# A change to a kernel

A Trainium2 kernel in raw Bass. Each change is traced through the code before it is run; then its result is given, and at the end why.

## The inputs

From the reference program:

~~~python
D_MODEL = 1024
BATCH = 1
SEQ = 512
DEPTH = 2
GRID_W = 64
CTX_LEN = 256
MIX_W = D_MODEL
DA_HEAD_DIM = 64
DA_W = MIX_W // 2
DA_HEADS = DA_W // (2 * DA_HEAD_DIM)
FN_W = MIX_W - DA_W
FN_GROUPS = 4
FN_GW = FN_W // FN_GROUPS
Q_BLOCK = 128
ROPE_THETA = 10000.0
ROPE_AXIS_DIM = DA_HEAD_DIM // 2
HY_FILTER_EMB = 33
HY_FILTER_HIDDEN = 64
HY_DECAY_TARGET = 1e-2
HY_FAST_DECAY = 0.3
HY_SLOW_DECAY = 1.5
FFN_HIDDEN = ((8 * D_MODEL // 3 + 127) // 128) * 128
N_MOD = 6
LN_EPS = 1e-5
F32 = jnp.float32
N_MIXERS = 2
N_HEADS = 8
HEAD_DIM = D_MODEL // N_HEADS
CHUNK = 64
N_GROUPS = 4
EXPERTS_PER_GROUP = 8
N_EXPERTS = N_GROUPS * EXPERTS_PER_GROUP
TOP_K = 2
D_EXPERT = D_MODEL // 2
MOE_BLOCK = 128
EPS = 1e-6
_drawn_inputs = setup_inputs
def setup_inputs(seed=0):
    out = dict(first_inputs(seed))
    for name, value in second_inputs(seed + 1).items():
        if name != "x":
            out[name + "_2"] = value
    return out
def setup_inputs(seed=0):
    import zlib
    import numpy as np
    out = dict(_drawn_inputs(seed))
    spreads = {}
    factors = {'ffn_conv_b': 3.782,
     'da_lam_q2': 2.94,
     'da_subln_g': 8.0,
     'hy_conv_b': 3.182,
     'hy_f_b1': 3.11,
     'hy_f_freq': 4.501,
     'ctx_2': 3.297,
     'c_ctx_2': 4.459,
     'onorm_a_2': 3.862}
    for name, (base, spread) in spreads.items():
        noise = np.random.default_rng([zlib.crc32(name.encode()), seed]).standard_normal(out[name].shape)
        drawn = base * np.exp(spread * noise) if base else spread * noise
        out[name] = jnp.asarray(drawn.astype(out[name].dtype))
    for name, factor in factors.items():
        out[name] = (out[name] * factor).astype(out[name].dtype)
    return out
~~~

## The kernel

This version passes the check below. Parts that the changes do not touch are left out, as marked.

~~~python
import math
from contextlib import ExitStack
import numpy as np
import concourse.bass as bass
from concourse import mybir
F32 = mybir.dt.float32
F32R = mybir.dt.float32r
I32 = mybir.dt.int32
U32 = mybir.dt.uint32
ALU = mybir.AluOpType
ACT = mybir.ActivationFunctionType
AX = mybir.AxisListType
ds = bass.ds
P = 128
D = 1024
KD = D // P
T = 512
# ... lines 18 to 24 left out
DHEADS = 8
NT = T // P
NTC = TC // P
NTA = NT + NTC
KEYS = TC + T
# ... lines 30 to 120 left out
class Core:
# ... lines 122 to 128 left out
        self.ps = stack.enter_context(nc.psum_tensor("psum", [P, 8, 512], F32))
# ... lines 130 to 188 left out
    def load_slab(self, sp, n):
        if n >= SLOTS:
            sp.wait_ge(self.slab_out[n % SLOTS], n // SLOTS)
        for (off, dims), src in self.slabs[n][0]:
            sp.dma_start(self.view(RING0 + (n % SLOTS) * SLOT + off, *dims), src)\
# ... lines 194 to 210 left out
class Stage:
# ... lines 212 to 217 left out
    def sync(self, sp): pass
# ... lines 219 to 224 left out
    def wait(self, act):
        act.wait_ge(self.loaded, self.base + 16)
# ... lines 227 to 315 left out
class Norm(Stage):
# ... lines 317 to 321 left out
        self.after, self.next, self.beside = after, None, None
# ... lines 323 to 409 left out
    def scalar(self, act):
# ... lines 411 to 425 left out
        for k in range(KD):
            act.wait_ge(self.dve, self.dve_inv + k + 1)
            v = self.dst[:, k, :]
            if self.shift is None:
                ins = act.activation(v, v, ACT.Copy, scale=self.scale(k))
# ... lines 431 to 440 left out
def high(c, act, out, v):
    return act.activation(c.rounded(out), v, ACT.Copy)
# ... lines 443 to 572 left out
class Opening(Stage):
# ... lines 574 to 610 left out
    def sync(self, sp):
        c, d = self.c, self.c.d
        x = d["x_t"].rearrange("(k p) t -> p k t", p=P)
        for i in range(4):
            sp.dma_start(c.x[:, 2 * i:2 * i + 2, :], x[:, 2 * i:2 * i + 2, :]).then_inc(self.x_in[i], 16)
        sp.dma_start(c.hc, d["ctx_t"].rearrange("(k p) t -> p k t", p=P)).then_inc(self.hc_in, 16)
# ... lines 617 to 690 left out
class AttentionIn(Stage):
    BESIDE = [2, 5, 8, 12, 14, 17, 19, 20]
    def __init__(self, core, side):
# ... lines 694 to 703 left out
        self.table, self.table0 = core.shared("table_in", 16)
# ... lines 705 to 767 left out
    def scalar(self, act):
        c = self.c
        act.dma_start(c.view(A_ROPE, 2 * T), c.d["rope"]).then_inc(self.table, 16)
# ... lines 771 to 779 left out
    def vector(self, dve):
        c = self.c
        cos, sin = c.view(A_ROPE, T), c.view(A_ROPE + T, T)
        dve.wait_ge(self.table, self.table0 + 16)
# ... lines 784 to 813 left out
class Attention(Stage):
# ... lines 815 to 845 left out
        cols = ((slice(512, KEYS), slice(0, 512)), (slice(0, KEYS - 512), slice(KEYS - 512, KEYS)))[half][wide]
# ... lines 847 to 864 left out
    def keep_out(self, act, i):
        act.wait_ge(self.out, i + 1)
        act.activation(self.raw[:, i, :], self.c.ps[:, 7, 256:256 + P], ACT.Copy).then_inc(self.kept, 1)
        act.wait_ge(self.kept, i + 1)
        act.activation(self.c.view(A_TMP, P), self.raw[:, i, :], ACT.Square, accum_out=self.ms[:, i:i + 1])
    def exponentials(self, act, i):
# ... lines 871 to 873 left out
        for half in range(2):
            act.activation(self.e(i, half), self.score(i, half), ACT.Exp, bias=self.nms[:, i % 2, half:half + 1],
# ... lines 876 to 920 left out
    def scalar(self, act):
# ... lines 922 to 925 left out
        act.activation(self.lame, c.ps[:, 7, 0:2], ACT.Exp).then_inc(self.lam_exp, 1)
        self.exponentials(act, 0)
        pt = c.view(A_PT, NTA, T)
        for i in range(self.TILES):
# ... lines 930 to 936 left out
            act.activation(pt[:, 0:4, cols], c.ps[:, 6, :].rearrange("p (k n) -> p k n", k=4), ACT.Copy)
            act.activation(pt[:, 4:6, cols], c.ps[:, 7, 0:256].rearrange("p (k n) -> p k n", k=2), ACT.Copy)
# ... lines 939 to 1522 left out
    def open_units(self, act):
        self.c.arrived(act, self.n[0])
        self.parts.open_high(act, self.unit(0), self.unit(1))
    def tensor(self, pe):
        c = self.c
        for j, m in enumerate(self.order):
            if j >= 8:
                pe.wait_ge(self.free, self.free0 + j - 7)
            if j == 0:
                zero, one = self.parts.first_two(pe, (c.ps[:, 0, :], c.ps[:, 1, :]), (self.unit(0), self.unit(1)))
                zero.then_inc(self.full, 1)
                one.then_inc(self.full, 1)
            elif j > 1:
                self.parts.product(pe, c.ps[:, j % 8, :], j, self.unit(j)).then_inc(self.full, 1)
            if j % 4 == 3:
                c.used(pe.drain(), self.n[j // 4])
    def scalar(self, act):
        c = self.c
        self.parts.make_high(act, 2, self.unit(2), None, 0)
        for j in range(UNITS, 24):
            if j % 4 == 0:
                c.arrived(act, self.n[j // 4])
            self.parts.make_high(act, j, self.unit(j), self.full, self.full0 + j - UNITS + 1)
    def vector(self, dve):
        c = self.c
        rows = T // GRID_W
        for j in range(2, UNITS):
            self.parts.make_low(dve, j, self.unit(j))
        for j in range(24):
            m = j % 8
            ps = c.ps[:, j % 8, :]
            u, y = c.view(B_U + T * m, T), c.view(B_Y + T * m, T)
            if j + UNITS < 24:
                self.parts.make_low(dve, j + UNITS, self.unit(j + UNITS))
            dve.wait_ge(self.full, self.full0 + j + 1)
            if j < 8:
                dve.tensor_copy(u, ps).then_inc(self.free, 1)
                continue
            dve.drain()
            if j >= 16:
                dve.tensor_tensor(y, y, ps, ALU.mult).then_inc(self.free, 1)
                continue
            dve.tensor_tensor(u, u, ps, ALU.mult).then_inc(self.free, 1)
            dve.drain()
            dve.tensor_scalar(y, u, c.par("conv_b1", m), None, ALU.mult)
            for tap, name in ((-1, "conv_b0"), (1, "conv_b2")):
                dve.drain()
                if m < 4:
                    uv = u.rearrange("p (r g) -> p r g", r=rows)
                    yv = y.rearrange("p (r g) -> p r g", r=rows)
                    src = uv[:, :, 0:GRID_W - 1] if tap < 0 else uv[:, :, 1:GRID_W]
                    dst = yv[:, :, 1:GRID_W] if tap < 0 else yv[:, :, 0:GRID_W - 1]
                else:
                    src = u[:, 0:T - GRID_W] if tap < 0 else u[:, GRID_W:T]
                    dst = y[:, GRID_W:T] if tap < 0 else y[:, 0:T - GRID_W]
                dve.scalar_tensor_tensor(out=dst, in0=src, scalar=c.par(name, m), in1=dst,
                                         op0=ALU.mult, op1=ALU.add)
G_MASK = W0
MASKS = 13 * HALF
G_GATE = G_MASK + MASKS
G_G, G_BETA, G_GC = G_GATE, G_GATE + 96, G_GATE + 192
G_T1, G_T2 = G_GATE + 288, G_GATE + 384
G_ROW = G_GATE + 480
G_KZ = G_GATE + 512
G_QSQ = G_KZ + KEYS
G_QK = G_QSQ + T
G_Q = G_QK + T
G_K = G_Q + T
G_V = G_K + KEYS
G_KT = G_V + KEYS
G_VT = G_KT + KEYS
G_COL = G_VT + KEYS
G_S = G_COL + 160
G_O = G_S + 2 * 4 * P
G_OSQ = G_O + T
G_LANE = G_OSQ + T
COMPACT = NTA * HALF
L_T, L_A, L_L, L_X, L_TTC = (COMPACT * i for i in range(5))
L_TT, L_KBG, L_M = (5 * COMPACT + KEYS * i for i in range(3))
L_QD = L_M + KEYS
# ... lines 1603 to 1609 stand in the diff
    def __init__(self, core):
        self.c = core
        self.n = core.slab(k_slab(core.d["w_in_a_2"][0], 4 * D, 4 * D + 32))
        self.rows, self.rows0 = core.shared("table_in", 64)
        (self.full, self.sigmoid, self.shifted, self.soft, self.gate, self.turned) = (
            core.sem("gate_" + n) for n in ("full", "sigmoid", "shifted", "soft", "gate", "turned"))
        self.rowed, self.rowed0 = core.shared("route_rowed", 1)
        v = core.view
        self.g, self.beta, self.gcum = v(G_G, NTA, 16), v(G_BETA, NTA, 16), v(G_GC, NTA, 16)
        self.t1, self.t2 = v(G_T1, NTA, 16), v(G_T2, NTA, 16)
        self.alog, self.dt = v(G_ROW, 16), v(G_ROW + 16, 16)
        self.kept = v(G_LANE + LANE, KEYS)
        self.ba = core.ps[:, 2, 0:32 * NTA].rearrange("p (t n) -> p t n", n=32)
    def fetch(self, act):
        c, d = self.c, self.c.d
        act.dma_start(self.alog, d["a_log_a_2"].rearrange("a b c -> (a b c)").partition_broadcast(P)).then_inc(self.rows, 16)
        act.dma_start(self.dt, d["dt_bias_a_2"].rearrange("a b c -> (a b c)").partition_broadcast(P)).then_inc(self.rows, 16)
        act.dma_start(c.view(G_MASK, MASKS), d["masks"]).then_inc(self.rows, 16)
    def tile(self, pe, k, ctx):
        c = self.c
        src, bank, n = (c.hc, 1, TC) if ctx else (c.h, 0, T)
        pe.matmul(c.ps[0:32, bank, 0:n], c.slot(self.n, KD, 32)[:, k, :], src[:, k, :],
                  start=(k == 0), stop=(k == KD - 1)).then_inc(self.full, 1)
    def keep_rows(self, dve):
        dve.wait_ge(self.full, 2 * KD)
        dve.tensor_copy(self.kept[0:32, :], self.c.pair(0, KEYS)[0:32, :]).then_inc(self.rowed, 1)
    def turn(self, pe):
        c = self.c
        pe.wait_ge(self.rowed, self.rowed0 + 1)
        for t in range(NTA):
            at = T + P * t if t < NTC else P * (t - NTC)
            ins = pe.transpose(c.ps[:, 2, 32 * t:32 * t + 32], self.kept[0:32, at:at + P], c.const("ident")[0:32, 0:32])
        ins.then_inc(self.turned, 1)
    def row(self, v):
        return v.unsqueeze(1).to_broadcast([P, NTA, 16])
    def shift(self, dve):
        dve.wait_ge(self.rows, self.rows0 + 48)
        dve.wait_ge(self.turned, 1)
        dve.tensor_tensor(self.t1, self.ba[:, :, 16:32], self.row(self.dt), ALU.add).then_inc(self.shifted, 1)
    def rates(self, act):
        act.wait_ge(self.rows, self.rows0 + 48)
        act.activation(self.alog, self.alog, ACT.Exp)
        act.wait_ge(self.shifted, 1)
        act.activation(self.t2, self.t1, ACT.Abs)
        act.drain()
        act.activation(self.t2, self.t2, ACT.Exp, scale=-1.0)
        act.drain()
        act.activation(self.t2, self.t2, ACT.Ln, bias=self.c.eps(2)).then_inc(self.soft, 1)
        act.activation(self.beta, self.ba[:, :, 0:16], ACT.Sigmoid).then_inc(self.sigmoid, 1)
    def decay(self, dve):
        dve.wait_ge(self.soft, 1)
        dve.scalar_tensor_tensor(out=self.t1, in0=self.t1, scalar=0.0, in1=self.t2, op0=ALU.max, op1=ALU.add)
        dve.drain()
        dve.tensor_tensor(self.t1, self.t1, self.row(self.alog), ALU.mult)
        dve.drain()
        dve.tensor_scalar(self.g, self.t1, -1.0, None, ALU.mult).then_inc(self.gate, 1)
    def sum(self, pe):
        pe.wait_ge(self.gate, 1)
        pe.matmul(self.c.ps[:, 3, 0:96], self.c.const("cum_f"), self.c.view(G_G, 96), start=True, stop=True)
        pe.matmul(self.c.ps[:, 3, 96:192], self.c.const("cum_b"), self.c.view(G_G, 96), start=True, stop=True)\
            .then_inc(self.turned, 1)
    def keep_sums(self, dve):
        dve.wait_ge(self.sigmoid, 1)
        dve.wait_ge(self.turned, 2)
        for b in range(2):
            dve.tensor_copy(self.gcum[:, :, 8 * b:8 * b + 8],
                            self.c.ps[:, 3, 96 * b:96 * b + 96].rearrange("p (t n) -> p t n", n=16)[:, :, 8 * b:8 * b + 8])
class DeltaIn(Stage):
    def __init__(self, core, layer, context, gates, heads):
        super().__init__(core)
        self.layer, self.context, self.gates, self.heads = layer, context, gates, heads
        self.summed, self.summed0 = core.shared("norm_pe", 2)
        self.squared, self.squared0 = core.shared("norm_act", 2 * KD + 2)
        self.normed, self.normed0 = core.shared("norm_dve", 2 * KD + 4)
        self.tiles, self.tiles0 = core.shared("x_tile", 2 * KD)
        self.root_x, self.root_c = core.view(G_LANE + 768 * KD, T), core.view(G_LANE + 768 * KD + T, TC)
    def few(self, root, i):
        return self.square(0, i == 1)[:, 0:root.shape[1] // 32]
    def square(self, k, ctx):
        return self.c.view(G_LANE + (512 * KD + 256 * k if ctx else 512 * k), TC if ctx else T)
    def tensor(self, pe):
# ... lines 1691 to 1693 left out
                pe.wait_ge(self.squared, self.squared0 + KD * i + k + 1)
                ins = pe.matmul(c.ps[:, 2 + i, 0:(T, TC)[i]], c.const("one_over_d"), self.square(k, i == 1),
                                start=(k == 0), stop=(k == KD - 1))
            ins.then_inc(self.summed, 1)
        c.arrived(pe, self.gates.n)
        for k in range(KD):
            pe.wait_ge(self.tiles, self.tiles0 + k + 1)
            self.gates.tile(pe, k, False)
        self.heads.project(pe, 0, 0, range(KD))
        for k in range(KD):
            pe.wait_ge(self.tiles, self.tiles0 + KD + k + 1)
            self.gates.tile(pe, k, True)
        c.used(pe.drain(), self.gates.n)
    def scalar(self, act):
        c, heads = self.c, self.heads
        self.gates.fetch(act)
        for k in range(KD):
            act.activation(self.square(k, False), c.x[:, k, :], ACT.Square).then_inc(self.squared, 1)
        self.context.wait(act)
        for k in range(KD):
            act.activation(self.square(k, True), c.hc[:, k, :], ACT.Square).then_inc(self.squared, 1)
        for i, root in enumerate((self.root_x, self.root_c)):
            act.wait_ge(self.normed, self.normed0 + i + 1)
            act.activation(self.few(root, i), fine(root), ACT.Sqrt, bias=c.eps(1)).then_inc(self.squared, 1)
        for part in range(4):
            heads.weight_high(act, 0, part)
        for k in range(KD):
            act.wait_ge(self.normed, self.normed0 + k + 4)
            v = c.h[:, k, :]
            act.activation(v, v, ACT.Identity, scale=c.ada(self.layer, 1, k), bias=c.ada(self.layer, 0, k))\
                .then_inc(self.tiles, 1)
            act.wait_ge(self.tiles, self.tiles0 + k + 1)
            heads.lift(act, k, False)
        for k in range(KD):
            act.wait_ge(self.normed, self.normed0 + KD + k + 5)
            v = c.hc[:, k, :]
            act.activation(v, v, ACT.Identity, scale=c.ada(self.layer, 7, k), bias=c.ada(self.layer, 6, k))\
                .then_inc(self.tiles, 1)
            act.wait_ge(self.tiles, self.tiles0 + KD + k + 1)
            heads.lift(act, k, True)
    def vector(self, dve):
        c, heads, full = self.c, self.heads, self.gates.full
        def normed(i, root, src, dst):
            dve.wait_ge(self.squared, self.squared0 + 2 * KD + i + 1)
            few = self.few(root, i)
            dve.reciprocal(few, few)
            dve.drain()
            spread(dve, root, few)
            dve.drain().then_inc(self.normed, 1)
            for k in range(KD + 2):
                if k < KD:
                    dve.tensor_tensor(dst[:, k, :], src[:, k, :], root, ALU.mult).then_inc(self.normed, 1)
                if k >= 2:
                    dve.wait_ge(full, KD * i + k - 1)
                    heads.lower(dve, k - 2, i == 1)
        for i, root in enumerate((self.root_x, self.root_c)):
            dve.wait_ge(self.summed, self.summed0 + i + 1)
            dve.transpose(root, c.ps[:, 2 + i, 0:root.shape[1]])
            dve.drain().then_inc(self.normed, 1)
        normed(0, self.root_x, c.x, c.h)
        normed(1, self.root_c, c.hc, c.hc)
        self.gates.keep_rows(dve)
class DeltaHeads(Stage):
    PER = {"slab": 64, "full": 6, "centre": 5, "conv": 5, "silu": 6, "coef": 1, "nk": 1, "rows": 32,
           "osq": 1, "ofull": 1, "oturn": 1, "ostd": 1, "weighed": 1, "mixed": 1, "values_out": 1, "keys_out": 1, "qk": 1,
           "tri": 2, "cross": 2, "side": 1, "scored": 1, "a": 12, "a_in": 10, "a_out": 14, "x": 12,
           "upd": 12, "z": 10, "r": 10, "vn": 12, "vn_out": 13, "vnd": 10, "su": 10, "s": 10, "o": 1,
           "begun": 4, "grew": 5, "osum": 1}
    COUNTED = {"gram": ("begun", (1,)), "qkp": ("begun", (2,)), "turned": ("begun", (3, 4)),
               "flat": ("grew", (1, 3)), "grown": ("grew", (2, 4)), "eg": ("grew", (5,))}
    def __init__(self, core, gates):
        super().__init__(core)
        self.gates = gates
        self.s = {n: core.sem("dn_" + n) for n in self.PER}
        for n, (kept, _) in self.COUNTED.items():
            self.s[n] = self.s[kept]
        self.cols = core.sem("dn_cols")
        v = core.view
        self.q, self.k, self.v = v(G_Q, T), v(G_K, KEYS), v(G_V, KEYS)
        self.kt, self.vt = v(G_KT, NTA, P), v(G_VT, NTA, P)
# ... lines 1774 to 1780 stand in the diff
        self.order = [[0, 1, 2, 3, 4, 5], [1, 0, 5, 4, 3, 2]]
        self.o, self.o_sq = v(G_O, T), v(G_OSQ, T)
        core.mix = v(G_MIX, KD, T)
        self.before = len(core.slabs)
        slots = [RING0 + SLOT * ((self.before + i) % SLOTS) for i in range(SLOTS)]
        self.slab_high = v(slots[1], 4, KD, P)
        self.src = {False: (v(slots[2], KD, T), core.h, T), True: (v(slots[3] + KD * TC, KD, TC), core.hc, TC)}
        self.raised, self.raised0 = core.shared("parts_raised", 2 * KD)
        self.cut, self.cut0 = core.shared("parts_cut", 2 * KD)
        self.made, self.made0 = core.shared("parts_high", 4 * DHEADS)
        self.low, self.low0 = core.shared("parts_low", 4 * DHEADS)
    def weight_high(self, act, h, n):
        part = self.PARTS[n]
        self.wait(act, h, "slab", 64)
        high(self.c, act, self.slab_high[:, part], self.slab_dst()[:, part]).then_inc(self.made, 1)
    def lift(self, act, k, ctx):
        x_high, x, _ = self.src[ctx]
        high(self.c, act, x_high[:, k, :], x[:, k, :]).then_inc(self.raised, 1)
    def lower(self, dve, k, ctx):
        x_high, x, _ = self.src[ctx]
        dve.wait_ge(self.raised, self.raised0 + (KD if ctx else 0) + k + 1)
        low(self.c, dve, x[:, k, :], x_high[:, k, :]).then_inc(self.cut, 1)
    def weights_low(self, pool, h):
        for n, part in enumerate(self.PARTS):
            pool.wait_ge(self.made, 4 * h + (self.made0 + n + 1))
            low(self.c, pool, self.slab_dst()[:, part], self.slab_high[:, part]).then_inc(self.low, 1)
    def gpsimd(self, pool):
        for h in range(DHEADS):
            if h == 0:
                self.weights_low(pool, 0)
            self.halve_decays(pool, h)
            self.pool_head(pool, h)
            if h + 1 < DHEADS:
                self.weights_low(pool, h + 1)
        self.add_q(pool, DHEADS - 1)
        self.weigh_o(pool, DHEADS - 1)
    def halve_decays(self, pool, h):
        for l in range(2):
            m = self.lane(l, L_M, NTA, P)
            tri = self.c.const(("cum_f", "cum_b")[l]).unsqueeze(1).to_broadcast([P, NTA, P])
            self.wait(pool, h, "flat", l + 1)
            pool.tensor_tensor(m, m, tri, ALU.mult).then_inc(self.s["tri"], 1)
    def pool_head(self, pool, h):
        if h:
            self.add_q(pool, h - 1)
            self.wait(pool, h - 1, "o", 1)
            self.wait(pool, h - 1, "s", 10)
        self.wait(pool, h, "grown", 2)
        for l in range(2):
            end = P - 1 if l == 0 else 0
            pool.tensor_copy(self.gl[:, l, :], self.lane(l, L_KBG, NTA, P)[:, :, end])
        pool.tensor_copy(self.kz, self.k)
        pool.drain().then_inc(self.s["side"], 1)
        for l in range(2):
            pool.tensor_tensor(self.lane(l, L_QD, T), self.q, self.lane(l, L_KBG, KEYS)[:, TC:KEYS], ALU.mult)
        self.wait(pool, h, "qk", 1)
        for l in range(2):
            pool.tensor_tensor(self.lane(l, L_QK, T), self.qk, self.lane(l, L_M, KEYS)[:, TC:KEYS], ALU.mult)
        pool.drain().then_inc(self.s["scored"], 1)
        if h:
            self.weigh_o(pool, h - 1)
    def add_q(self, pool, h):
        self.wait(pool, h, "osq", 1)
        pool.tensor_tensor(self.o_sq, self.o_sq, self.q_sq, ALU.add).then_inc(self.s["ofull"], 1)
    def weigh_o(self, pool, h):
        self.wait(pool, h, "vn_out", 13)
        pool.tensor_tensor(self.mixed(h), self.mixed(h), self.o, ALU.mult).then_inc(self.s["weighed"], 1)
    def corner(self, l):
        first, second = self.halves()
        return (second, first) if l == 0 else (first, second)
    def halves(self):
        return (slice(0, HALF), slice(HALF, P))
    def lane(self, l, at, *dims):
        return self.c.view(G_LANE + LANE * l + at, *dims)
    def compact(self, l, at):
        return self.lane(l, at, NTA, HALF)
    def mixed(self, h):
        return self.c.view(G_MIX + h * T, T)
    def mask(self, v, l):
        return self.c.view(G_MASK + HALF * ((WHOLE + 1) * l + v), HALF).unsqueeze(1).to_broadcast([P, NTA, HALF])
    def ident(self):
        return self.c.view(G_MASK + MASKS - HALF, HALF).unsqueeze(1).to_broadcast([P, NTA, HALF])
    def product(self, l):
        return self.c.ps[:, 2 * l, 0:COMPACT].rearrange("p (t n) -> p t n", n=HALF)
    def inverse_bank(self, l):
        return self.c.ps[:, (3, 1)[l], 0:COMPACT]
    def inverse_sum(self, l):
        return self.inverse_bank(l).rearrange("p (t n) -> p t n", n=HALF)
    def st(self, l, i):
        return self.c.view(G_S + P * (4 * l + i), P)
    def wait(self, eng, h, name, n):
        if name in self.COUNTED:
            name, counts = self.COUNTED[name]
            n = counts[n - 1]
        eng.wait_ge(self.s[name], h * self.PER[name] + n)
    TILES = [(1, False), (1, True), (0, False), (2, True), (2, False), (3, False)]
    PARTS = (1, 0, 2, 3)
    def slab_dst(self):
        return self.c.view(RING0 + SLOT * (self.before % SLOTS), 4, KD, P)
    def sync(self, sp):
        c = self.c
        w = c.d["w_in_a_2"][0]
# ... lines 1883 to 1891 stand in the diff
            for part in range(4):
# ... lines 1893 to 1906 stand in the diff
        self.project(pe, 0, 1, range(KD))
        self.gates.turn(pe)
        for i in range(2, 5):
            self.project(pe, 0, i, range(KD))
        self.gates.sum(pe)
        self.project(pe, 0, 5, range(KD))
        pe.wait_ge(self.cols, 1)
        pe.transpose(c.ps[0:96, 6, 0:P], c.view(G_GC, 96), c.const("ident")).then_inc(self.gates.turned, 1)
        self.gram(pe, 0)
        self.scores(pe, 0)
        for h in range(DHEADS):
            self.tensor_invert(pe, h)
            self.tensor_scan(pe, h)
        self.tensor_sums(pe, DHEADS - 1)
    def vector(self, dve):
        self.convolve(dve, 0, 0)
        self.gates.shift(dve)
        for i in range(1, 3):
            self.convolve(dve, 0, i)
        self.gates.decay(dve)
        for i in range(3, 5):
            self.convolve(dve, 0, i)
        self.gates.keep_sums(dve)
        dve.drain().then_inc(self.cols, 1)
        for l in range(2):
            rows, cols = self.corner(l)
            dve.memset(self.lane(l, L_TT, NTA, P)[rows, :, cols], 0.0)
        self.column_scales(dve, 0)
        for l in range(2):
            self.weigh(dve, 0, l)
            self.scale_columns(dve, 0, l)
        for l in range(2):
            self.open_inverse(dve, 0, l)
        for h in range(DHEADS):
            self.vector_invert(dve, h)
            self.vector_scan(dve, h)
        self.turn_o(dve, DHEADS - 1)
        self.invert_root(dve, DHEADS - 1)
        self.norm_o(dve, DHEADS - 1)
    def scalar(self, act):
        self.centre(act, 0, 0)
        self.centre(act, 0, 1)
        self.silu(act, 0, 0)
        self.centre(act, 0, 2)
        self.silu(act, 0, 1)
        self.gates.rates(act)
        self.centre(act, 0, 3)
        self.silu(act, 0, 2)
        self.centre(act, 0, 4)
        self.silu(act, 0, 3)
        self.silu(act, 0, 4)
        self.keep_table(act)
        self.gate(act, 0)
        self.decay(act, 0, 0)
        self.decay(act, 0, 1)
        self.growth(act, 0)
        self.keep_scores(act, 0)
        for h in range(DHEADS):
            self.scalar_invert(act, h)
            self.scalar_scan(act, h)
        self.square_o(act, DHEADS - 1)
        self.deviate_o(act, DHEADS - 1)
    def project(self, pe, h, i, ks):
        c = self.c
        part, ctx = self.TILES[i]
        x_high, x, n = self.src[ctx]
        if ks[0] == 0:
            pe.wait_ge(self.low, 4 * h + (self.low0 + self.PARTS.index(part) + 1))
            if i >= 2:
                self.wait(pe, h, "conv", i - 1)
            elif i == 0 and h:
                self.wait(pe, h - 1, "values_out", 1)
            elif i == 1 and h > 1:
                self.wait(pe, h - 2, "mixed", 1)
        for k in ks:
            if h == 0 and i < 2:
                pe.wait_ge(self.cut, self.cut0 + (KD if ctx else 0) + k + 1)
            ins = three(c, pe, c.ps[:, 4 + i % 2, 0:n], self.slab_high[:, part, k, :], self.slab_dst()[:, part, k, :],
                        x_high[:, k, :], x[:, k, :], k == 0, k == KD - 1)
        if ks[-1] == KD - 1:
# ... lines 1987 to 2017 left out
    def tensor_invert(self, pe, h):
        c, s = self.c, self.s
        def place(l):
# ... lines 2021 to 2025 left out
            for half in self.halves():
                pe.matmul(self.inverse_bank(l)[half], c.const("ident")[half, half], self.lane(l, L_TTC, COMPACT)[half],
# ... lines 2028 to 2044 left out
        def update(v, l):
            TT, A, whole = self.compact(l, L_TTC), self.compact(l, L_A), self.lane(l, L_TT, NTA, P)
# ... lines 2047 to 2074 left out
                self.turn_keys(pe, h)
            for l in range(2):
                update(v, l)
            if v == 3 and h:
                self.tensor_sums(pe, h - 1)
    def tensor_scan(self, pe, h):
        c, s = self.c, self.s
        more = h + 1 < DHEADS
        for step in range(NTA):
            for l in range(2):
                i = 2 * step + l
                t = self.order[l][step]
                if step:
                    if i == 2:
                        self.wait(pe, h, "side", 1)
                    self.wait(pe, h, "s", i - 1)
                    pe.matmul(c.ps[:, 2 * l, 0:P], self.kz[:, P * t:P * t + P], self.st(l, 0), start=True, stop=True)\
                        .then_inc(s["z"], 1)
            if more:
                self.project(pe, h + 1, step, range(0, 2))
            for l in range(2):
                i = 2 * step + l
                t = self.order[l][step]
                if step:
                    self.wait(pe, h, "r", i - 1)
                    r = self.st(l, 1)
                else:
                    self.wait(pe, h, "a_out", 14)
                    self.wait(pe, h, "values_out", 1)
                    r = self.vt[:, t, :]
                pe.matmul(c.ps[:, 2 * l, P:2 * P], self.lane(l, L_TT, NTA, P)[:, t, :], r, start=True, stop=True)\
                    .then_inc(s["vn"], 1)
            if more:
                if step == 3:
                    self.gram(pe, h + 1)
                self.project(pe, h + 1, step, range(2, 5))
            for l in range(2):
                i = 2 * step + l
                t = self.order[l][step]
                if i == 2 * NTC:
                    self.wait(pe, h, "scored", 1)
                if t >= NTC:
                    out = c.ps[:, 1, P * (t - NTC):P * (t - NTC) + P]
                    cols = slice(P * (t - NTC), P * (t - NTC) + P)
                    pe.matmul(out, self.st(l, 0), self.lane(l, L_QD, T)[:, cols], start=(i == 2 * NTC), stop=False,
                              skip_group_check=True)
                self.wait(pe, h, "vn_out", i + 1)
                if t >= NTC:
                    pe.matmul(out, self.st(l, 2), self.lane(l, L_QK, T)[:, cols], start=False, stop=True,
                              skip_group_check=True)
                if i == 0:
                    self.wait(pe, h, "keys_out", 1)
                if step < NTA - 1:
                    self.wait(pe, h, "vnd", i + 1)
                    pe.matmul(c.ps[:, 2 * l, 2 * P:3 * P], self.kt[:, t, :], self.st(l, 3), start=True, stop=True)\
                        .then_inc(s["su"], 1)
            if more:
                self.project(pe, h + 1, step, range(5, KD))
                if step == 4:
                    self.scores(pe, h + 1)
        pe.drain().then_inc(s["o"], 1)
    def dest(self, i):
        return (self.k[:, TC:KEYS], self.k[:, 0:TC], self.q, self.v[:, 0:TC], self.v[:, TC:KEYS])[i]
    def tap(self, h, tap, part):
        return self.taps[:, tap, part, h:h + 1]
    def centre(self, act, h, i):
        part, ctx = self.TILES[i]
        self.wait(act, h, "full", i + 1)
        act.activation(self.dest(i), self.c.ps[:, 4 + i % 2, 0:TC if ctx else T], ACT.Copy, scale=self.tap(h, 1, part))\
            .then_inc(self.s["centre"], 1)
    def silu(self, act, h, i):
        self.wait(act, h, "conv", i + 1)
        act.activation(self.dest(i), self.dest(i), ACT.Silu).then_inc(self.s["silu"], 1)
    def gate(self, act, h):
        self.wait(act, h, "full", 6)
        act.activation(self.mixed(h), self.c.ps[:, 5, :], ACT.Silu).then_inc(self.s["silu"], 1)
    def convolve(self, dve, h, i):
        part, ctx = self.TILES[i]
        self.wait(dve, h, "centre", i + 1)
        conv3(dve, self.dest(i), self.c.ps[:, 4 + i % 2, :], self.tap(h, 0, part), self.tap(h, 2, part), TC if ctx else T)\
# ... lines 2155 to 2173 stand in the diff
        self.wait(act, h, "qkp", 1)
        if h:
            self.wait(act, h - 1, "scored", 1)
        act.activation(self.qk, self.c.ps[:, 3, :], ACT.Copy).then_inc(self.s["qk"], 1)
    def key_norms(self, act, h):
        self.wait(act, h, "coef", 1)
        act.activation(self.nk, self.sums, ACT.Sqrt).then_inc(self.s["nk"], 1)
    def keep_values(self, act, h):
        self.wait(act, h, "turned", 1)
        self.wait(act, h, "nk", 1)
        for t in range(NTA):
            ins = act.activation(self.vt[:, t, :], self.c.pair(4, KEYS)[:, P * t:P * t + P], ACT.Copy,
                                 scale=self.nk[:, t:t + 1])
        ins.then_inc(self.s["values_out"], 1)
    def keep_keys(self, act, h):
        self.wait(act, h, "turned", 2)
        act.activation(self.kt.rearrange("p t n -> p (t n)"), self.c.pair(6, KEYS), ACT.Copy).then_inc(self.s["keys_out"], 1)
    def square_q(self, act):
        act.activation(self.q_sq, self.q, ACT.Square, scale=P * math.sqrt(RMS_EPS))
    def keep_o(self, act, h):
        self.wait(act, h, "o", 1)
        act.activation(self.o, self.c.ps[:, 1, :], ACT.Copy).then_inc(self.s["vn_out"], 1)
    def square_o(self, act, h):
        self.wait(act, h, "vn_out", 13)
        if h:
            self.wait(act, h - 1, "mixed", 1)
        act.activation(self.o_sq, self.o, ACT.Square).then_inc(self.s["osq"], 1)
    def deviate_o(self, act, h):
        c = self.c
        self.wait(act, h, "oturn", 1)
        act.activation(self.root, fine(self.o_sq), ACT.Sqrt, bias=c.eps(5)).then_inc(self.s["ostd"], 1)
    def scalar_invert(self, act, h):
        c, s = self.c, self.s
        def keep_update(v, l):
            whole = self.lane(l, L_TT, NTA, P)
            rows, cols = self.corner(l)
            if v < WHOLE:
                self.wait(act, h, "upd", 2 * v + 1 + l)
                ins = act.activation(self.compact(l, L_TTC), self.inverse_sum(l), ACT.Copy)
            elif v == WHOLE:
                self.wait(act, h, "x", 2 * v - 1 + l)
                for half in (cols, rows):
                    ins = act.activation(whole[half, :, half], self.inverse_sum(l)[half], ACT.Copy)
            else:
                self.wait(act, h, "x", 2 * v - 1 + l)
                ins = act.activation(whole[cols, :, rows], self.product(l)[cols], ACT.Copy)
            ins.then_inc(s["a_out"], 1)
        def keep_corner(l):
            rows = self.corner(l)[0]
            self.wait(act, h, "a", 11 + l)
            act.activation(self.compact(l, L_A)[rows], self.product(l)[rows], ACT.Copy).then_inc(s["a_out"], 1)
        if h:
            self.square_o(act, h - 1)
        self.key_norms(act, h)
        for v in range(1, WHOLE + 1):
            for l in range(2):
                keep_update(v, l)
            if v == 1:
                self.keep_values(act, h)
            if v == 3:
                self.keep_keys(act, h)
            if v == 4:
                if h:
                    self.deviate_o(act, h - 1)
                self.square_q(act)
            if h + 1 < DHEADS and v < WHOLE:
                self.weight_high(act, h + 1, v - 1)
        for l in range(2):
            keep_corner(l)
        for l in range(2):
            keep_update(LEVELS - 1, l)
    def scalar_scan(self, act, h):
        c, s = self.c, self.s
        for i in range(2 * NTA):
            l = i % 2
            step = i // 2
            t = self.order[l][step]
            self.wait(act, h, "vn", i + 1)
            act.activation(self.st(l, 2), c.ps[:, 2 * l, P:2 * P], ACT.Copy, scale=self.coef[:, l, t:t + 1])\
                .then_inc(s["vn_out"], 1)
            if h + 1 < DHEADS and l:
                if step:
                    self.centre(act, h + 1, step - 1)
                if step == 0:
                    self.wait(act, h, "scored", 1)
# ... lines 2259 to 2269 left out
        if h + 1 < DHEADS:
# ... lines 2271 to 2286 left out
    def weigh(self, dve, h, l):
        m, g = self.lane(l, L_M, NTA, P), self.c.pair(6, KEYS).rearrange("p (t n) -> p t n", n=P)
# ... lines 2289 to 2297 left out
    def open_inverse(self, dve, h, l):
# ... lines 2299 to 2303 left out
        dve.transpose(self.lane(l, L_T, COMPACT), self.lane(l, L_TTC, COMPACT))
        dve.drain().then_inc(self.s["upd"], 1)
    def cross(self, dve, h, l):
        m, g = self.lane(l, L_M, NTA, P), self.c.pair(6, KEYS).rearrange("p (t n) -> p t n", n=P)
        rows, cols = self.corner(l)
# ... lines 2309 to 2314 left out
    def scan_columns(self, dve, h):
        for l in range(2):
            end = P - 1 if l == 0 else 0
            dve.tensor_copy(self.kd[:, l, :], self.lane(l, L_M, NTA, P)[:, :, end])
# ... lines 2319 to 2335 left out
    def vector_invert(self, dve, h):
# ... lines 2337 to 2340 left out
        def turn(v, l):
            self.wait(dve, h, "x", 2 * v - 1 + l)
            if v < WHOLE:
                ins = dve.transpose(self.lane(l, L_T, COMPACT), self.inverse_bank(l))
# ... lines 2345 to 2364 left out
    def vector_scan(self, dve, h):
        c, s = self.c, self.s
        more = h + 1 < DHEADS
# ... lines 2368 to 2427 left out
TABLE = (BLOCKS + 2) * P
class Route(Stage):
    def __init__(self, core, i, norm):
# ... lines 2431 to 2456 left out
        self.pairs, self.lane = self.floats[:, P + BLOCKS + 4:counts - 1], self.floats[:, counts - 1:counts]
# ... lines 2458 to 2466 left out
    def keep_rows(self, act, i):
        act.wait_ge(self.turned, self.base["turned"] + i + 1)
        rows = self.ht[:, i // 2, :].rearrange("p (k h q) -> p h k q", k=KD, h=2)[:, i % 2]
        act.activation(rows, self.c.ps[:, i % 4, :].rearrange("p (q k) -> p k q", k=KD), ACT.Copy)\
            .then_inc(self.turned_out, 1)
    def scalar(self, act):
        c = self.c
        act.wait_ge(self.logits, self.base["logits"] + 1)
        act.activation(self.lg_rows[64:100, :], c.ps[64:100, 6, :], ACT.Copy).then_inc(self.rowed, 1)
        act.wait_ge(self.sub, self.base["sub"] + 1)
        act.activation(self.eg, self.eg, ACT.Exp).then_inc(self.exp, 1)
# ... lines 2478 to 2480 left out
        act.activation(self.e2, self.e2, ACT.Exp).then_inc(self.exp, 1)
# ... lines 2482 to 2536 left out
    def vector(self, dve):
# ... lines 2538 to 2555 left out
        def scaled(out, a, by, b, op0=ALU.mult, op1=ALU.add):
# ... lines 2557 to 2599 left out
        dve.tensor_scalar(same, evens, self.lane, None, ALU.is_equal)
        dve.tensor_scalar(half, self.lane, 0.5, None, ALU.mult)
        ts(half_up, self.lane, 0.5, 0.5, ALU.mult, ALU.add)
# ... lines 2603 to 2621 left out
        scaled(neg_light, half_up, heavies, self.lane, ALU.min, ALU.subtract)
# ... lines 2623 to 2693 left out
class Experts(Stage):
# ... lines 2695 to 2729 left out
    def sync(self, sp):
        sp.wait_ge(self.route.planned, self.route.base["planned"] + 1)
        first, more = self.steps(sp)
        def load(step, i, o, j, fresh=False, after=None):
            e = sp.value_load(self.plan[0:1, ds(2 * step + o, 1)], min_val=0, max_val=EXPERTS - 1)
            s = 3 * (o % 2) + j
            if not fresh:
                if j < 2:
                    sp.wait_ge(self.hidden, 4 * i + (2 * o + j + 1))
                else:
                    sp.wait_ge(self.result, 2 * i + (o + 1))
            if after:
                sp.wait_ge(after, 16 * i + 16)
            src = (self.w1, self.w3, self.w2)[j][ds(e, 1)].rearrange("a (p k) n -> p (a k) n", p=P)
            sp.dma_start(self.slot(s, *((KD, 512) if j < 2 else (4, D))), src).then_inc(self.w_in[s], 16)
        load(0, first, 0, 0, True)
        load(0, first, 0, 1, True)
        sp.wait_ge(self.c.stage_end, 4 * self.number)
# ... lines 2748 to 2753 left out
        with sp.Fori(0, more - 1) as step:
# ... lines 2755 to 2920 left out
    def scalar(self, act):
# ... lines 2922 to 2924 left out
        def gt(i, o):
            act.wait_ge(self.turned, 4 * i + (2 * o + 1))
            act.activation(self.gt_sb[:, 0:4, :].rearrange("p k n -> p (k n)"), c.ps[:, 0, :], ACT.Copy).then_inc(self.gt, 1)
# ... lines 2928 to 2936 left out
        def ht(i, o):
            act.wait_ge(self.hturned, 2 * i + (o + 1))
            act.activation(self.ht_sb.rearrange("p k n -> p (k n)"), c.ps[:, 4, :], ACT.Copy).then_inc(self.ht, 1)
        def y_heavy(i, o):
            act.wait_ge(self.result, 2 * i + (o + 3))
            self.wait_sent(act, i, o)
            act.activation(self.y_sb[:, o % 2, 512:D], c.ps[:, 6, :], ACT.Copy).then_inc(self.y_out, 1)
        def y_light(i, o):
            act.wait_ge(self.result, 2 * i + (o + 3))
            self.wait_sent(act, i, o)
            act.activation(self.y_sb[0:64, o % 2, 512:D], c.ps[64:P, 5, :], ACT.Copy).then_inc(self.y_out, 1)
# ... lines 2948 to 3041 left out
        self.rows = [core.shared(f"combine_rows{t}", 16) for t in range(NT)]
# ... lines 3043 to 3046 left out
        rows = self.c.d["pair_rows"].rearrange("(k t p) n -> p t k n", k=2, t=NT)
# ... lines 3048 to 3073 left out
class Store(Stage):
# ... lines 3075 to 3078 left out
    def sync(self, sp):
        out = self.c.d["out"].rearrange("(k p) t -> p k t", p=P)
        for k in range(KD):
            sp.wait_ge(self.norm.tiles, self.norm.tiles0 + k + 1)
            sp.dma_start(out[:, k, :], self.c.h[:, k, :]).then_inc(self.stored, 16)
        sp.wait_ge(self.stored, self.base + 16 * KD)
def stages(core):
# ... lines 3086 to 3125 left out
    for i in range(2):
        l = 2 + i
        if i == 0:
# ... lines 3129 to 3131 left out
            gates = DeltaGates(c)
            heads = DeltaHeads(c, gates)
            add(DeltaIn(c, l, ffn.ahead, gates, heads), joined=True)
# ... lines 3135 to 3154 left out
def build(nc, d):
    with ExitStack() as stack:
# ... lines 3157 to 3164 left out
        def _(sp):
            n = 0
            plan[0].sync(sp)
            for s in plan:
                if isinstance(s, DeltaHeads):
                    while n < s.before:
                        core.load_slab(sp, n)
                        n += 1
                    s.sync(sp)
                if isinstance(s, Experts):
                    while n < s.at:
                        core.load_slab(sp, n)
                        n += 1
                    s.sync(sp)
                    sp.wait_ge(core.stage_end, 4 * (s.number + 1))
                    combine = plan[s.index + 1]
                    for t in range(NT):
                        combine.wait_rows(sp, t)
            while n < len(core.slabs):
                core.load_slab(sp, n)
                n += 1
            plan[-1].sync(sp)
# ... lines 3187 to 3227 left out
    rows = np.concatenate([vec[n].reshape(k, P) for n, k in _VECTORS])
# ... lines 3229 to 3235 left out
def tensors(nc, arrays):
# ... lines 3237 to 3241 left out
    d["table"] = nc.dram_tensor("table", (TABLE, 2), I32).ap()
# ... lines 3243 to 3252 left out
~~~

## The check

Each version is built for the chip and then run in the instruction-level simulator with its race detector on. The run must end, and the outputs must be finite and agree with the reference within bounds. A version can fail by a data race, a semaphore race, a deadlock, NaN or inf, wrong values, a read of memory that it has not written, or a refusal by the build. The simulator fills memory that was never written with NaN and refuses most reads of bytes that still belong to an earlier tile.

## Change 1, to the kernel above

~~~diff
--- before.py
+++ after.py
@@ -1603,7 +1603,6 @@
 L_QK = L_QD + T
 LANE = L_QK + T
 G_MIX = G_LANE + 2 * LANE
-G_ROWS = G_MIX + KD * T
 LEVELS = 7
 WHOLE = 5
 class DeltaGates:
@@ -1774,7 +1773,6 @@
         self.g_all, self.beta_all, self.gcum_all = (v(at, NTA, 2, DHEADS) for at in (G_G, G_BETA, G_GC))
         self.kd, self.gl, self.eg, self.bg, self.coef, self.ahead = (v(G_COL + 12 * i, 2, NTA) for i in range(6))
         self.sums, self.inverse, self.nk, self.root = (v(G_COL + 72 + 6 * i, n) for i, n in enumerate((NTA, NTA, NTA, T // 32)))
-        self.rows_sb = v(G_ROWS, NTA, P)
         self.table = core.d["h_rows"][0:2 * NTA, :]
         self.taps = v(PAR0 + PAR["conv_a0"][0], 3, 3, DHEADS)
         self.kz, self.q_sq, self.qk = v(G_KZ, KEYS), v(G_QSQ, T), v(G_QK, T)
@@ -1883,9 +1881,6 @@
         slot = self.before % SLOTS
         if self.before >= SLOTS:
             sp.wait_ge(c.slab_out[slot], self.before // SLOTS)
-        def load_rows(h, l):
-            rows = self.table.rearrange("(t l) (b n) -> l b t n", l=2, n=P)[l, h]
-            sp.dma_start(self.rows_sb, rows.partition_broadcast(P)).then_inc(self.s["rows"], 16)
         for h in range(DHEADS):
             if h:
                 self.wait(sp, h - 1, "full", 6)
@@ -1893,14 +1888,13 @@
                 at = h * P + D * part
                 sp.dma_start(self.slab_dst()[:, part], w[:, at:at + P].rearrange("(k p) n -> p k n", p=P))\
                     .then_inc(self.s["slab"], 16)
-            if h == 0:
+            if h:
+                self.wait(sp, h - 1, "scored", 1)
+            else:
                 sp.wait_ge(self.gates.rows, self.gates.rows0 + 64)
-                load_rows(0, 0)
-            self.wait(sp, h, "grown", 1)
-            load_rows(h, 1)
-            if h + 1 < DHEADS:
-                self.wait(sp, h, "grown", 2)
-                load_rows(h + 1, 0)
+            for l in range(2):
+                rows = self.table.rearrange("(t l) (b n) -> l b t n", l=2, n=P)[l, h]
+                sp.dma_start(self.lane(l, L_KBG, NTA, P), rows.partition_broadcast(P)).then_inc(self.s["rows"], 16)
         self.wait(sp, DHEADS - 1, "full", 6)
     def tensor(self, pe):
         c = self.c
@@ -2155,19 +2149,20 @@
             .then_inc(self.s["conv"], 1)
     def keep_table(self, act):
         act.wait_ge(self.gates.turned, 3)
-        act.activation(self.rows_sb[0:96, 0, :], self.c.ps[0:96, 6, 0:P], ACT.Copy).then_inc(self.cols, 1)
+        staged = self.lane(0, L_KBG, P)[0:96, :]
+        act.activation(staged, self.c.ps[0:96, 6, 0:P], ACT.Copy).then_inc(self.cols, 1)
         act.wait_ge(self.cols, 2)
-        act.dma_start(self.table.rearrange("a (b n) -> (a b) n", n=P), self.rows_sb[0:96, 0, :]).then_inc(self.gates.rows, 16)
+        act.dma_start(self.table.rearrange("a (b n) -> (a b) n", n=P), staged).then_inc(self.gates.rows, 16)
     def decay(self, act, h, l):
         c, s = self.c, self.s
-        m, rows = self.lane(l, L_M, NTA, P), self.rows_sb
+        m, rows = self.lane(l, L_M, NTA, P), self.lane(l, L_KBG, NTA, P)
         self.wait(act, h, "rows", 16 * l + 16)
         for t in range(NTA):
             act.activation(m[:, t, :], rows[:, t, :], ACT.Relu, scale=-1.0, bias=self.gcum_all[:, t, l, h:h + 1])
         act.drain()
         flat = self.lane(l, L_M, KEYS)
         act.activation(flat, flat, ACT.Exp, scale=-1.0).then_inc(s["grew"], 1)
-        act.activation(self.lane(l, L_KBG, NTA, P), rows, ACT.Exp).then_inc(s["grew"], 1)
+        act.activation(rows, rows, ACT.Exp).then_inc(s["grew"], 1)
     def growth(self, act, h):
         act.activation(self.eg, self.gcum_all[:, :, :, h].rearrange("p t l -> p l t"), ACT.Exp).then_inc(self.s["grew"], 1)
     def keep_scores(self, act, h):
~~~

### Trace

1. Hunks in order.
 - `G_ROWS` goes. It was the address `G_MIX + KD * T`.
 - `self.rows_sb`, the single row buffer of `NTA * P` words, goes.
 - `load_rows` goes from `DeltaHeads.sync`.
 - The two `grown` waits and the three `load_rows` calls go. In their place come a wait on `scored` of head h-1 (or `gates.rows` at `rows0 + 64` for h = 0) and a loop issuing two DMAs into `lane(0, L_KBG)` and `lane(1, L_KBG)`, each adding 16 to `s["rows"]`.
 - `keep_table` stages in `lane(0, L_KBG, P)[0:96, :]` instead of `rows_sb`.
 - `decay` reads rows from `lane(l, L_KBG, NTA, P)` and its last Exp is in place.

2. Addresses. P = 128, T = 512 and NTA = 6 (`order` lists tiles 0 to 5), so TC = 256 and KEYS = 768. `COMPACT = NTA * HALF` = 6*64 = 384. `L_TT` = 1920, `L_KBG` = 1920 + 768 = 2688, `L_M` = 3456, `L_QD` = 4224, `L_QK` = 4736, `LANE` = 5248. Lane 0 rows occupy 2688 to 3456 past G_LANE, lane 1 rows 7936 to 8704. Rows of `[P, 6, 128]` are 768 words, exactly KEYS. The shape fits, and memory use shrinks.

3. Do the first writes in `L_KBG` fall on live data of `DeltaIn`? `square(k, False)` lies at 512*k, so squares 5 and 6 cover 2560 to 3584. Their readers are the norm matmuls, whose `summed` increment leads through `normed` and the gates to `turned` 3. `keep_table` opens with `act.wait_ge(self.gates.turned, 3)`, so that use is over. `kept` is at 5248 to 6016 and the roots start at 6144; neither meets lane 0 or lane 1 `L_KBG`. Context squares end at 4096 + 2048 = 6144, below 7936. `few` of context reuses the start of that range. Nothing live is hit.

4. Staging. ACT copies PSUM bank 6, `[0:96, 0:P]`, to 128 words of lane 0 and increments `cols`. DVE's increment made it 1, PE waits for 1 before the transpose that leads to `turned` 3, so ACT's brings it to 2. `act.wait_ge(self.cols, 2)` then guards the DMA to `table`. That DMA is the fourth 16 on `gates.rows`. SP waits `rows0 + 64`, the full sum of all four DMAs, before it overwrites the staging bytes and reads `table`. Both the DRAM read after write and the SBUF write after read close on that line.

5. Does the in-place Exp spoil what `decay` still needs? The loop of six Relu instructions reads `rows[:, t, :]` into `m`; then `act.drain()`; then Exp over `flat`; then `act.activation(rows, rows, ACT.Exp)`. The drain finishes the Relu reads before the write. Input and output ranges are identical, fp32 in SBUF, legal on ScalarE.

6. Does the new load for head h overwrite `L_KBG` while head h-1 still reads it? The printed readers after `decay` are in `pool_head`: `self.gl` copy and the `L_QD` products. Both precede `pool.drain().then_inc(self.s["scored"], 1)`. SP waits `self.wait(sp, h - 1, "scored", 1)`, value h, so those readers are done. Lines 2289 to 2297 and 2319 to 2335 are left out; any DVE reader there cannot be judged.

7. Could the moved wait block SP in a cycle? For h = 1, SP waits `full` of head 0 at 6, loads the slab, then waits `scored` 1. Pool reaches `scored` of head 0 from `grown`, `qk` and `flat` of head 0, none of which needs rows of head 1 from SP. The slab for head 1 is issued before that wait, so `weights_low(pool, 1)`, which comes later on Pool, gets its input. At h = 7 the shape is the same, and afterwards only `full` of head 7 is awaited. No cycle shows in the printed lines.

8. Counts on `s["rows"]`. PER is 32. For h = 0, SP issues DMA A (l = 0, into lane 0) and DMA B (l = 1, into lane 1) back to back: the loop body holds only `sp.dma_start(...).then_inc(self.s["rows"], 16)`, with no wait between. `decay(act, 0, 0)` waits `16 * 0 + 16` = 16, and `decay(act, 0, 1)` waits 32. The second is the total of both and safe. Is the first?

9. The removed code issued `load_rows(0, 0)`, then `self.wait(sp, h, "grown", 1)`, then `load_rows(h, 1)`. `grown` 1 comes from the end of `decay(0, 0)`, which itself had waited 16. Hence at most one rows DMA was in flight, and 16 could be met by A alone. Likewise `load_rows(h + 1, 0)` stood behind `grown` 2. Those waits protected the shared buffer and also kept the increments apart; the change drops both.

10. Now A and B are in flight together on one semaphore. The Trainium skill's page "DMA: Bandwidth & Descriptors" says a DMA's engines each post their own +1 and that a wait for one DMA's count can pass on a mixture when two in-flight DMAs share a semaphore, so each in-flight slot needs its own. It also says completion is not in order per issuing queue. With 128 partitions outermost, both DMAs spread over 16 engines: 10 increments of A and 6 of B reach 16 while parts of lane 0 are still unwritten. Issuing both from SP does not order them.

11. Consequence at head 0: `rows[:, 0, :]` of lane 0 is read by the Relu after a wait of 16 that B's increments can satisfy. Middle head 3: base 96, wait 112, with A and B of head 3 both outstanding after `scored` of head 2; same fault. Head 7: wait 240 of 256, same. The ambiguity is in the wait itself from the first head on, and it carries an unordered DMA write against an ACT read of lane 0 `L_KBG`.

12. Is the semaphore used safely elsewhere in the same style? `slab` takes four DMAs, and `weight_high` waits for `self.wait(act, h, "slab", 64)`, the total. `gates.rows` is awaited at 48 and 64; the 48 comes from three DMAs issued by ACT, and the fourth is issued only after `rates` on ACT has waited for 48. Both are totals of what can be outstanding, unlike the wait of 16 out of 32.

13. Weighing. Addresses, staging, in-place Exp, write after read against Pool and the SP order all close. What stays open is the wait at 32h + 16, which either of two unordered DMAs can help to meet, first at `decay(act, 0, 0)`. The related data race on lane 0 is a result of that same wait, so the semaphore fault is expected to be named first. The forecast is a semaphore race.

Verdict before the run: it fails with a semaphore race (chance of passing: 10 in 100).

### Result

The version failed with a semaphore race.

~~~text
SemaphoreRace: Activation (I-16487) waits for semaphore $183 dn_rows >= 16, which can be met by SP (I-279) (incremented it to 16) and also by SP (I-280) (incremented it to 32): on hardware the wait may pass after either.
~~~

## Trying a fix

Steps 8 and 10 found it: the `dn_rows >= 16` wait is `decay(act, 0, 0)`, and I-279 and I-280 are the two row DMAs. Waiting for 32, their total, in both calls keeps the early loads and needs no second semaphore.

~~~diff
--- before.py
+++ after.py
@@ -2157,5 +2157,5 @@
         c, s = self.c, self.s
         m, rows = self.lane(l, L_M, NTA, P), self.lane(l, L_KBG, NTA, P)
-        self.wait(act, h, "rows", 16 * l + 16)
+        self.wait(act, h, "rows", 32)
         for t in range(NTA):
             act.activation(m[:, t, :], rows[:, t, :], ACT.Relu, scale=-1.0, bias=self.gcum_all[:, t, l, h:h + 1])
~~~

Each head now waits for 32h + 32, which only both of its DMAs complete. The next pair is issued after `scored` of this head, and Pool reaches that only after `grown` 2, hence after both waits; no later increment can stand in. SP needs nothing from `decay` of a head before issuing that head's rows, so no cycle appears. The remaining risk is a left-out DVE reader of `L_KBG`, which `scored` alone might not order. Chance of passing: 83 in 100.

The patched version passed the check.

The run confirms that waiting for both DMAs closes the fault in the simulator; the patched version was not run on a chip. The patch cures it: the count now shows that both lanes have landed. It gives up the overlap of lane 0's `decay` with lane 1's load; a semaphore per lane, incremented by that lane's DMA in `DeltaHeads.sync` and awaited in `decay`, would keep that, but it was not tried. The dropped buffer and the two loads issued together stay. The words "early loads" fit only lane 1: lane 0's load for the next head used to wait for `grown` 2 and now waits for `scored`, which Pool reaches later. No DVE reader of `L_KBG` upset the run.

## Why change 1 failed

A wait for part of what two unordered DMAs add to one semaphore shows neither of them complete. In the passing kernel the same semaphore and the same `16 * l + 16` were sound, because `self.wait(sp, h, "grown", 1)` held back the second load until `decay(act, h, 0)` had passed its wait, and the wait on `grown` 2 did the same for the next head's load and `decay(act, h, 1)`.

A chip could be harmed: the Trainium skill's DMA page reports stale data on trn2 from such shared counts. The damage in this kernel is not run.

The trace in hindsight. The forecast was right, and by the right cause. Steps 8 to 10 decided it. Step 11's numbers hold: head 3 waits 3*32 + 16 = 112, head 7 waits 240 of 256. The address sums of step 2 recount correctly (5*384 = 1920, then 2688, 3456, 4224, 4736, 5248).

Step 6 left unseen DVE readers of `L_KBG` open, in left-out lines. The patched version passed with that part unaltered, which settles the doubt for the simulator only. It also supports steps 4, 5 and 7. The lane 0 race of step 13 goes with the same patch.

To carry over. When a change removes a wait that stood between two DMAs counting on one semaphore, recheck every wait for less than the total outstanding. It can ask for the sum of both, or each DMA can have its own semaphore, or the second DMA's increments can again be ordered after the wait or after the increments that the wait counts.
